# A change to a kernel

A Trainium2 kernel in Tile. Each change is traced through the code before it is run; then its result is given, and at the end why.

## The reference

~~~python
import jax, jax.numpy as jnp
from jax import lax
import numpy as np
D_MODEL = 1024
BATCH = 1
SEQ = 4096
DEPTH = 1
HEAD_DIM = 64
SB_HEADS = 8
SW_HEADS = 8
SW_KV_HEADS = 2
SB_WIDTH = SB_HEADS * HEAD_DIM
SW_WIDTH = SW_HEADS * HEAD_DIM
SW_KV_WIDTH = SW_KV_HEADS * HEAD_DIM
MIX_WIDTH = SB_WIDTH + SW_WIDTH
WINDOW = 128
BLOCK = 128
RMS_EPS = 1e-6
NEG_INF = -1e30
IN_SPLIT_SIZES = (SB_WIDTH, SB_WIDTH, SB_WIDTH, SB_WIDTH, SW_WIDTH, SW_KV_WIDTH, SW_KV_WIDTH, SW_WIDTH)
IN_WIDTH = 4 * SB_WIDTH + 2 * SW_WIDTH + 2 * SW_KV_WIDTH
kernel_name = "hymba_stickbreak_swa_sink_adaln"
def rmsnorm(x, g):
    xf = x.astype(jnp.float32)
    y = xf * lax.rsqrt(jnp.mean(xf * xf, axis=-1, keepdims=True) + RMS_EPS)
    return (y * g.astype(jnp.float32)).astype(x.dtype)
def alibi_slopes(n):
    return jnp.asarray([2.0 ** (-8.0 * (h + 1) / n) for h in range(n)], dtype=jnp.float32)
def stick_breaking_attention(q, k, v):
    S, Dh = q.shape[1], q.shape[3]
    scale = Dh ** -0.5
    outs = []
    for start in range(0, S, BLOCK):
        end = start + BLOCK
        qb = q[:, start:end]
        kb = k[:, :end]
        vb = v[:, :end]
        z = jnp.einsum('bqhd,bkhd->bhqk', qb, kb).astype(jnp.float32) * scale
        qpos = start + jnp.arange(BLOCK)[:, None]
        kpos = jnp.arange(end)[None, :]
        causal = kpos < qpos
        log_beta = jax.nn.log_sigmoid(z)
        log_1mb = jnp.where(causal, jax.nn.log_sigmoid(-z), 0.0)
        later = lax.cumsum(log_1mb, axis=3, reverse=True) - log_1mb
        w = jnp.where(causal, jnp.exp(log_beta + later), 0.0)
        outs.append(jnp.einsum('bhqk,bkhd->bqhd', w.astype(v.dtype), vb))
    return jnp.concatenate(outs, axis=1)
def sliding_window_sink_attention(q, k, v, sinks, slopes):
    B, S, H, Dh = q.shape
    Hkv = k.shape[2]
    G = H // Hkv
    nb = S // BLOCK
    qb = q.reshape(B, nb, BLOCK, Hkv, G, Dh)
    def band(t):
        tb = t.reshape(B, nb, BLOCK, Hkv, Dh)
        prev = jnp.pad(tb[:, :-1], ((0, 0), (1, 0), (0, 0), (0, 0), (0, 0)))
        return jnp.concatenate([prev, tb], axis=2)
    kb, vb = band(k), band(v)
    s = jnp.einsum('bnqhgd,bnshd->bhgnqs', qb, kb).astype(jnp.float32) * (Dh ** -0.5)
    r = jnp.arange(BLOCK)[:, None]
    j = jnp.arange(2 * BLOCK)[None, :]
    rel = (BLOCK + r - j)
    kpos = (jnp.arange(nb)[:, None, None] - 1) * BLOCK + j[None]
    valid = (rel >= 0)[None] & (rel < WINDOW)[None] & (kpos >= 0)
    m = slopes.reshape(Hkv, G)[:, :, None, None, None]
    logits = s - m * rel.astype(jnp.float32)
    logits = jnp.where(valid, logits, NEG_INF)
    sink = jnp.broadcast_to(sinks.astype(jnp.float32).reshape(1, Hkv, G, 1, 1, 1),
                            logits.shape[:-1] + (1,))
    p = jax.nn.softmax(jnp.concatenate([logits, sink], axis=-1), axis=-1)[..., :-1]
    o = jnp.einsum('bhgnqs,bnshd->bnqhgd', p.astype(v.dtype), vb)
    return o.reshape(B, S, H, Dh)
def setup_inputs(seed: int = 0) -> dict:
    key = jax.random.key(seed)
    ks = jax.random.split(key, 11)
    D = D_MODEL
    x = jax.random.normal(ks[0], (BATCH, SEQ, D), jnp.float32)
    c = jax.random.normal(ks[1], (BATCH, D), jnp.float32)
    w_ada = jax.random.normal(ks[2], (DEPTH, D, 3 * D), jnp.float32) * (0.5 * D ** -0.5)
    b_ada = jax.random.normal(ks[3], (DEPTH, 3 * D), jnp.float32) * 0.01
    norm_g = 1.0 + 0.01 * jax.random.normal(ks[4], (DEPTH, D), jnp.float32)
    w_in = jax.random.normal(ks[5], (DEPTH, D, IN_WIDTH), jnp.float32) * (D ** -0.5)
    sinks = jax.random.normal(ks[6], (DEPTH, SW_HEADS), jnp.float32) * 0.5
    w_out = jax.random.normal(ks[7], (DEPTH, MIX_WIDTH, D), jnp.float32) * (MIX_WIDTH ** -0.5)
    final_g = 1.0 + 0.01 * jax.random.normal(ks[8], (D,), jnp.float32)
    return {"x": x, "c": c, "w_ada": w_ada, "b_ada": b_ada, "norm_g": norm_g,
            "w_in": w_in, "sinks": sinks, "w_out": w_out, "final_g": final_g}
def reference(x, c, w_ada, b_ada, norm_g, w_in, sinks, w_out, final_g):
    B, S, _ = x.shape
    slopes = alibi_slopes(SW_HEADS)
    offsets = np.cumsum(IN_SPLIT_SIZES)[:-1].tolist()
    cond = jax.nn.silu(c)
    for l in range(DEPTH):
        mod = cond @ w_ada[l] + b_ada[l]
        shift, scale, gate = jnp.split(mod, 3, axis=-1)
        h = rmsnorm(x, norm_g[l]) * (1.0 + scale[:, None, :]) + shift[:, None, :]
        proj = h @ w_in[l]
        sb_q, sb_k, sb_v, sb_g, sw_q, sw_k, sw_v, sw_g = jnp.split(proj, offsets, axis=-1)
        y_sb = stick_breaking_attention(
            sb_q.reshape(B, S, SB_HEADS, HEAD_DIM),
            sb_k.reshape(B, S, SB_HEADS, HEAD_DIM),
            sb_v.reshape(B, S, SB_HEADS, HEAD_DIM)).reshape(B, S, SB_WIDTH)
        y_sb = y_sb * jax.nn.silu(sb_g)
        y_sw = sliding_window_sink_attention(
            sw_q.reshape(B, S, SW_HEADS, HEAD_DIM),
            sw_k.reshape(B, S, SW_KV_HEADS, HEAD_DIM),
            sw_v.reshape(B, S, SW_KV_HEADS, HEAD_DIM),
            sinks[l], slopes).reshape(B, S, SW_WIDTH)
        y_sw = y_sw * jax.nn.silu(sw_g)
        y = jnp.concatenate([y_sb, y_sw], axis=-1) @ w_out[l]
        x = x + gate[:, None, :] * y
    return rmsnorm(x, final_g)
_drawn_inputs = setup_inputs
def setup_inputs(seed=0):
    import zlib
    import numpy as np
    out = dict(_drawn_inputs(seed))
    spreads = {}
    factors = {'b_ada': 8.0, 'norm_g': 8.0, 'sinks': 200.0, 'final_g': 200.0}
    for name, (base, spread) in spreads.items():
        noise = np.random.default_rng([zlib.crc32(name.encode()), seed]).standard_normal(out[name].shape)
        drawn = base * np.exp(spread * noise) if base else spread * noise
        out[name] = __import__('jax').numpy.asarray(drawn.astype(out[name].dtype))
    for name, factor in factors.items():
        out[name] = (out[name] * factor).astype(out[name].dtype)
    return out
~~~

## The kernel

This version passes the check below. Parts that the changes do not touch are left out, as marked.

~~~python
from contextlib import ExitStack
import concourse.bass as bass
import concourse.tile as tile
from concourse import mybir
from concourse._compat import with_exitstack
F32 = mybir.dt.float32
F16 = mybir.dt.float16
BF16 = mybir.dt.bfloat16
I32 = mybir.dt.int32
AF = mybir.ActivationFunctionType
ALU = mybir.AluOpType
PSUM = bass.MemoryType.PSUM
DRAM = bass.MemoryType.DRAM
D = 1024
KD = D // 128
NCH = 26
SBQ, SBK, SBV, SBG, SWQ, SWK, SWV, SWG = 0, 4, 8, 12, 16, 20, 21, 22
T = 512
NB = T // 128
EPS = 1e-6
HS = 16.0
WS = 1024.0
PROJ = 1.0 / (HS * WS)
YS = 1.0 / 16.0
# ... lines 25 to 30 stand in the diff
        self.tc, self.nc = tc, tc.nc
        self.x, self.c, self.w_ada, self.b_ada, self.norm_g = x[0], c, w_ada[0], b_ada, norm_g
# ... lines 33 to 39 stand in the diff
        self.const = p
        d = ctx.enter_context(tc.tile_pool(name="dram", bufs=1, space=DRAM))
        self.wsc = [d.tile([128, KD, 2, 128], F16, name=f"wsc{i}") for i in range(NCH)]
        self.ident = p.tile([128, 128], F32, name="ident")
        self.wo = p.tile([128, KD, 2, D], F16, name="wo")
# ... lines 45 to 50 stand in the diff
        self.sink = p.tile([128, 8], F32, name="sink")
        self.nsink = p.tile([128, 8], F32, name="nsink")
        self.mh = p.tile([128, 1], F32, name="mh")
        self.alive = p.tile([128, 4], F32, name="alive")
    def open_work(self, ctx, sfx, bufs):
        self.P = {}
        for nm, n in bufs.items():
            kw = dict(space=PSUM) if nm in ("mm", "z", "pv") else {}
            self.P[nm] = ctx.enter_context(self.tc.tile_pool(name=nm + sfx, bufs=n, **kw))
    def f32t(self):
        return self.P["f"].tile([128, D], F32, tag="f", name="f")
    def mm(self):
        return self.P["mm"].tile([128, 512], F32, tag="mm", name="mm")
    def setup_small(self):
        nc = self.nc
        P = self.P
        rows = P["f"].tile([40, 128], F32, tag="f", name="rows")
        nc.sync.dma_start(out=rows[0:8, :], in_=self.c.rearrange("o (k p) -> (o k) p", p=128))
        nc.sync.dma_start(out=rows[8:16, :], in_=self.norm_g.rearrange("o (k p) -> (o k) p", p=128))
        nc.sync.dma_start(out=rows[16:40, :], in_=self.b_ada.rearrange("o (k p) -> (o k) p", p=128))
        nc.gpsimd.memset(self.ident, 0.0)
# ... lines 72 to 77 stand in the diff
        col = self.const.tile([128, 40], F32, name="col")
        nc.vector.tensor_copy(col, ps[:, 0:40])
        cond = self.const.tile([128, KD], F32, name="cond")
# ... lines 81 to 133 stand in the diff
        nc.vector.tensor_scalar(out=self.nsink, in0=self.sink, scalar1=-1.0, scalar2=None, op0=ALU.mult)
        rel = self.P["y32"].tile([128, 256], F32, tag="y32", name="rel")
        nc.gpsimd.iota(rel, pattern=[[-1, 256]], base=128, channel_multiplier=1,
                       allow_small_or_imprecise_dtypes=True)
        nc.vector.tensor_scalar(out=self.bias, in0=rel, scalar1=-1.0, scalar2=None, op0=ALU.mult)
        nc.gpsimd.affine_select(out=self.bias, in_=self.bias, pattern=[[-1, 256]], compare_op=ALU.is_ge,
                                fill=NEG, base=128, channel_multiplier=1)
        nc.gpsimd.affine_select(out=self.bias, in_=self.bias, pattern=[[1, 256]], compare_op=ALU.is_ge,
                                fill=NEG, base=-1, channel_multiplier=-1)
        nc.gpsimd.memset(self.d1, 1.0)
        nc.gpsimd.affine_select(out=self.d1, in_=self.d1, pattern=[[0, 4], [1, 256]], compare_op=ALU.is_ge,
                                fill=0.0, base=-128, channel_multiplier=-1)
# ... lines 146 to 208 stand in the diff
        nc.gpsimd.tensor_scalar(out=r, in0=ssq, scalar1=1.0 / D, scalar2=EPS, op0=ALU.mult, op1=ALU.add)
        nc.gpsimd.tensor_tensor(out=r, in0=r, in1=self.mh, op=ALU.pow)
        return r
    def x_load(self, src):
# ... lines 213 to 215 left out
    def ssq(self, xt):
        junk = self.P["h32"].tile([128, D], BF16, tag="h32", name="junk")
        ssq = self.P["sm"].tile([128, 1], F32, tag="ssq", name="ssq")
        self.nc.scalar.activation(junk, xt, AF.Square, accum_out=ssq)
        return self.rinv(ssq)
    def x_norm(self, xt):
        r = self.ssq(xt)
        self.nc.vector.tensor_scalar(out=xt, in0=xt, scalar1=r, scalar2=None, op0=ALU.mult)
    def x_items(self, s, row0):
# ... lines 225 to 238 stand in the diff
                for i in range(2):
                    kk = k + j
                    nc.tensor.transpose(ps[:, j * 256 + i * 128: j * 256 + (i + 1) * 128],
                                        st[2 * g + i][:, kk * 128:(kk + 1) * 128], self.ident)
            h = self.P["h32"].tile([128, 2, 256], F32, tag="h32", name="h32")
            for j in range(2):
                kk = k + j
                nc.scalar.activation(h[:, j, :], ps[:, j * 256:(j + 1) * 256], AF.Identity,
                                     bias=self.s16[:, kk:kk + 1], scale=self.a16[:, kk:kk + 1])
            cols = slice(g * 256, (g + 1) * 256)
            nc.vector.tensor_copy(hT[:, k:k + 2, 0, cols], h)
            nc.gpsimd.tensor_tensor(out=hT[:, k:k + 2, 1, cols], in0=h, in1=hT[:, k:k + 2, 0, cols], op=ALU.subtract)
        out = []
        for g in range(2):
            out.append(([(0.0, lambda g=g: load(g))], [(0.0, lambda g=g: norm(g))],
                        [(440.0, lambda g=g, k=k: tr(g, k)) for k in range(0, KD, 2)]))
        return out
    def chunk_items(self, s, c, evac):
        nc = self.nc
        st = {}
        items = []
# ... lines 260 to 266 stand in the diff
                    nc.tensor.matmul(out=ps, lhsT=w[:, k, a, :], rhs=hT[:, k, b, :],
                                     start=(k == 0 and i == 0), stop=(k == KD - 1 and i == 2))
            if k0 == KD - 2:
                evac(ps)
                del self.wq[(s, c)]
        for k0 in range(0, KD, 2):
            items.append((1300.0, lambda k0=k0: part(k0)))
        return items
    def split_heads(self, ps, dst, scale=(PROJ, PROJ)):
        nc = self.nc
        a, b = scale
        nc.scalar.activation(dst[0:64, 0], ps[0:64], AF.Copy, scale=a)
        nc.scalar.activation(dst[64:128, 1], ps[64:128], AF.Copy, scale=b)
        nc.vector.scalar_tensor_tensor(out=dst[64:128, 0], in0=ps[0:64], scalar=a, in1=dst[0:64, 0],
                                       op0=ALU.mult, op1=ALU.subtract)
        nc.vector.scalar_tensor_tensor(out=dst[0:64, 1], in0=ps[64:128], scalar=b, in1=dst[64:128, 1],
                                       op0=ALU.mult, op1=ALU.subtract)
    def evac_q(self, s, pair):
        def f(ps):
            nc = self.nc
            t = self.P["q"].tile([128, 2, 2, T], F16, tag="q", name="q")
# ... lines 288 to 293 left out
    def evac_k(self, s, pair, pool):
        def f(ps):
            t = self.P[pool].tile([128, 2, T], F16, tag=pool, name=pool)
# ... lines 297 to 299 left out
    def evac_g(self, s, pair):
        def f(ps):
            nc = self.nc
            t = self.P["gs"].tile([128, T], F32, tag="gs", name="gs")
# ... lines 304 to 307 left out
    def v_items(self, s, blk0):
        nc = self.nc
        st = {}
# ... lines 311 to 319 left out
        def part(tb, k0):
            if k0 == 0:
                st["ps"] = self.mm()
            hT, ps = self.hT[s], st["ps"]
# ... lines 324 to 329 left out
        def shared(tb):
            hT = self.hT[s]
# ... lines 332 to 344 left out
        items.append([(1350.0, lambda tb=tb: shared(tb)) for tb in range(NB)])
        return items
    def att_s1(self, s, pair, g, st):
        nc = self.nc
        P = self.P
# ... lines 350 to 352 left out
        kp = self.kp[4 if sw else pair]
# ... lines 354 to 373 left out
        if not sw:
            nb = P["nb"].tile([128, 4, 256], F32, tag="nb", name="nb")
            be = P["beta"].tile([128, 4, 256], F32, tag="beta", name="beta")
# ... lines 377 to 382 left out
            nc.vector.tensor_tensor_scan(out=nbf, data0=nbf, data1=d1, initial=1.0, op0=ALU.mult, op1=ALU.max)
            if self.general:
                nc.vector.tensor_copy(self.carry[:, 2 * g:2 * g + 2, 2 * pair:2 * pair + 2].rearrange("p i h -> p h i"),
                                      nb[:, :, 0].rearrange("p (h i) -> p h i", i=2))
            elif s * NB + 2 * g >= 2:
                nc.vector.tensor_tensor(out=self.alive, in0=self.alive, in1=nb[:, :, 0], op=ALU.max)
            nc.vector.tensor_tensor(out=be[:, :, 0:255], in0=be[:, :, 0:255], in1=nb[:, :, 1:256], op=ALU.mult)
            w = be
        else:
            sp = P["nb"].tile([128, 4, 256], F32, tag="nb", name="sp")
            p = P["beta"].tile([128, 4, 256], F32, tag="beta", name="p")
            nm = P["sm"].tile([128, 4], F32, tag="nm", name="nm")
            sm = P["sm"].tile([128, 4], F32, tag="smm", name="smm")
            es = P["sm"].tile([128, 4], F32, tag="es", name="es")
            h0 = (pair - 4) * 2
            first = (s == 0 and g == 0 and not self.general)
            for u in range(4):
                h = h0 + u // 2
                c0 = 128 if (first and u % 2 == 0) else 0
                bias = self.bias0 if (self.general and g == 0 and u % 2 == 0) else self.bias
                nc.vector.tensor_tensor_reduce(out=sp[:, u, c0:256], in0=z[:, u, c0:256], in1=bias[:, c0:256],
                                               scale=-2.0 ** -(h + 1), scalar=self.nsink[:, h:h + 1], op0=ALU.add, op1=ALU.min,
                                               accum_out=nm[:, u:u + 1])
            for u in range(4):
                c0 = 128 if (first and u % 2 == 0) else 0
                if c0:
                    nc.gpsimd.memset(p[:, u, 0:128], 0.0)
                nc.scalar.activation(p[:, u, c0:256], sp[:, u, c0:256], AF.Exp, scale=-1.0, bias=nm[:, u:u + 1],
                                     accum_out=sm[:, u:u + 1])
            sk = self.sink[:, h0:h0 + 2].unsqueeze(2).to_broadcast([128, 2, 2])
            nc.vector.tensor_tensor(out=es.rearrange("p (a b) -> p a b", b=2), in0=nm.rearrange("p (a b) -> p a b", b=2),
                                    in1=sk, op=ALU.add)
            nc.scalar.activation(es, es, AF.Exp)
            nc.vector.tensor_tensor(out=sm, in0=sm, in1=es, op=ALU.add)
            nc.vector.reciprocal(sm, sm)
            for u in range(4):
# ... lines 419 to 427 stand in the diff
    def att_s2(self, st):
        wT = st["wT"] = self.P["wT"].tile([128, 2, KD, 128], F16, tag="wT", name="wT")
        for e in range(2):
            self.nc.sync.dma_start_transpose(out=wT[:, e], in_=st["w"][:, e, :])
    def att_s3(self, s, pair, g, st, blk0):
        nc = self.nc
        sw = pair >= 4
        wT = st["wT"].rearrange("p e (h c) n -> p e h (c n)", h=2)
        pv = self.P["pv"].tile([128, 256], F32, tag="pv", name="pv")
        b = blk0 + 2 * g
        for n, (vb, c0, c1, o0) in enumerate(((b, 128, 384, 0), (b - 1, 0, 128, 0), (b + 1, 384, 512, 128))):
            v = self.v[vb]
            for i, (a, e) in enumerate(PASSES):
                for h in range(2):
                    vc = 512 + (pair - 4) // 2 * 64 if sw else pair * 128 + h * 64
                    nc.tensor.matmul(out=pv[h * 64:(h + 1) * 64, o0:o0 + c1 - c0], lhsT=v[:, a, vc:vc + 64],
                                     rhs=wT[:, e, h, c0:c1], start=(n == 0 and i == 0), stop=(n == 2 and i == 2),
                                     skip_group_check=True)
        cols = slice(g * 256, (g + 1) * 256)
        if self.general and not sw:
            nc.vector.tensor_copy(self.acc[:, pair, cols], pv)
            return
        self.gate(s, pair, g, pv)
    def gate(self, s, pair, g, pv):
        nc = self.nc
        if g == 0:
            self.yT[(s, pair)] = self.P["yT"].tile([128, 2, T], F16, tag="yT", name="yT")
        y = self.yT[(s, pair)]
        cols = slice(g * 256, (g + 1) * 256)
        y32 = self.P["y32"].tile([128, 256], F32, tag="y32", name="y32")
        nc.vector.tensor_tensor(out=y32, in0=pv, in1=self.g[(s, pair)][:, cols], op=ALU.mult)
        nc.vector.tensor_copy(y[:, 0, cols], y32)
        nc.gpsimd.tensor_tensor(out=y[:, 1, cols], in0=y32, in1=y[:, 0, cols], op=ALU.subtract)
    def o_items(self, s, tb, row0):
        nc = self.nc
        st = {}
        items = []
        rows = bass.ds(row0 + tb * 128, 128)
        def part(n, m0):
# ... lines 467 to 469 left out
            if m0 == 0:
                st["ps"] = self.mm()
            ps = st["ps"]
            for m in range(m0, m0 + 2):
                y = self.yT[(s, m)]
                for i, (a, b) in enumerate(PASSES):
                    nc.tensor.matmul(out=ps, lhsT=y[:, a, tb * 128:(tb + 1) * 128],
                                     rhs=self.wo[:, m, b, n * 512:(n + 1) * 512],
                                     start=(m == 0 and i == 0), stop=(m == 7 and i == 2))
            if m0 == 6:
                xt = st["x"]
                sl = slice(n * 512, (n + 1) * 512)
                nc.vector.scalar_tensor_tensor(out=xt[:, sl], in0=ps, scalar=OUTS, in1=xt[:, sl],
                                               op0=ALU.mult, op1=ALU.add)
                if n == 1:
                    r = self.ssq(xt)
                    nc.vector.scalar_tensor_tensor(out=xt, in0=xt, scalar=r, in1=self.fg, op0=ALU.mult, op1=ALU.mult)
                    nc.sync.dma_start(out=self.out[rows, :], in_=xt)
        for n in range(2):
# ... lines 489 to 499 stand in the diff
        self.hT, self.q, self.k, self.g, self.v, self.yT, self.wq = {}, {}, {}, {}, {}, {}, {}
        self.kp = [self.P["kp"].tile([128, 2, 128], F16, name=f"kp{i}") for i in range(5)]
# ... lines 502 to 508 stand in the diff
        self.setup_masks()
        for i in range(5):
            nc.gpsimd.memset(self.kp[i], 0.0)
        v0 = self.P["v"].tile([128, 2, 640], F16, tag="v", name="v")
# ... lines 513 to 525 stand in the diff
        last_group = {}
        for s in range(NS):
# ... lines 528 to 536 stand in the diff
            vo = [0, 1, 4, 2, 3]
            for i in vo[:nv]:
                add(vi[i])
            for p in range(1, 4):
                add(self.chunk_items(s, SWQ + p, self.evac_q(s, 4 + p)))
                pair_groups(s, 4 + p)
                if s > 0:
                    add(self.o_items(s - 1, p - 1, (s - 1) * T), last_group[s - 1])
                elif p < 3:
# ... lines 546 to 552 stand in the diff
                          self.chunk_items(s, SBQ + p, self.evac_q(s, p)),
                          self.chunk_items(s, SBG + p, self.evac_g(s, p))]
# ... lines 555 to 600 stand in the diff
        t = 0
        for i, (ns, f, after) in enumerate(fill):
            while done_s3[0] < after or (t < nt and due[t] <= start[i] and ready(t, i)):
                run_tick(t)
                t += 1
            f()
        while t < nt:
            run_tick(t)
            t += 1
    def reach_flag(self):
        nc = self.nc
        m = self.P["sm"].tile([128, 1], F32, tag="ssq", name="am")
        nc.vector.tensor_reduce(out=m, in_=self.alive, op=ALU.max, axis=mybir.AxisListType.X)
        ps = self.mm()
        nc.tensor.transpose(ps[0:1, 0:128], m, self.ident)
# ... lines 616 to 618 left out
    def older(self, qb, idx):
        nc = self.nc
        P = self.P
        kt = P["kv"].tile([128, 8, 128], F16, tag="ko", name="ko")
        vt = P["kv"].tile([128, 2, 512], F16, tag="vo", name="vo")
# ... lines 624 to 626 left out
        for h in range(8):
            for j in range(2):
                nc.tensor.matmul(out=z[:, h, :], lhsT=self.q[("G", h // 2)][:, j, h % 2, qb * 128:(qb + 1) * 128],
                                 rhs=kt[:, h, :], start=(j == 0), stop=(j == 1))
        st = {"w": P["w16"].tile([128, 2, D], F16, tag="w16", name="w16o")}
        for e in range(2):
            nb = P["nb"].tile([128, 4, 129], F32, tag="nb", name="nbo")
            be = P["beta"].tile([128, 4, 128], F32, tag="beta", name="beo")
# ... lines 635 to 639 left out
            nc.vector.memset(nb, 0.0)
            nc.scalar.activation(nb[:, :, 0:128], zz, AF.Sigmoid, scale=-0.125)
            nc.scalar.activation(be, zz, AF.Sigmoid, scale=0.125)
            nbf = nb.rearrange("p u n -> p (u n)")[:, ::-1]
            d1f = d1.rearrange("p u n -> p (u n)")[:, ::-1]
            nc.vector.tensor_tensor_scan(out=nbf, data0=nbf, data1=d1f, initial=1.0, op0=ALU.mult, op1=ALU.max)
            nc.vector.tensor_copy(cr, nb[:, :, 0])
            nc.vector.tensor_tensor(out=be, in0=be, in1=nb[:, :, 1:129], op=ALU.mult)
            w, t = be.rearrange("p u n -> p (u n)"), st["w"][:, :, 512 * e:512 * e + 512]
            nc.scalar.activation(t[:, 0], w, AF.Copy, scale=WS)
            nc.vector.scalar_tensor_tensor(out=t[:, 1], in0=w, scalar=WS, in1=t[:, 0], op0=ALU.mult, op1=ALU.subtract)
        self.att_s2(st)
        wT = st["wT"]
        pv = P["pv"].tile([128, 4, 128], F32, tag="pv", name="pvo")
        for p in range(4):
            for i, (a, b) in enumerate(PASSES):
                for h in range(2):
                    c = (2 * p + h) * 64
                    nc.tensor.matmul(out=pv[h * 64:(h + 1) * 64, p, :], lhsT=vt[:, a, c:c + 64],
                                     rhs=wT[:, b, 2 * p + h, :], start=(i == 0), stop=(i == 2), skip_group_check=True)
        acc = self.acc[:, :, qb * 128:(qb + 1) * 128]
        nc.vector.tensor_tensor(out=acc, in0=pv, in1=acc, op=ALU.add)
# ... lines 662 to 668 stand in the diff
        nblk = NS * NB + 3
        self.kd = dp.tile([nblk, 128, 8, 128], F16, name="kd")
        self.vd = dp.tile([nblk, 128, 2, 512], F16, name="vd")
        gp = self.P["gp"]
        self.acc = gp.tile([128, 4, T], F32, name="acc")
        self.carry = gp.tile([128, NB, 8], F32, name="carry")
        self.bias0 = gp.tile([128, 256], BF16, name="bias0")
        vprev = gp.tile([128, 2, 640], F16, name="vprev")
        self.kp = [self.P["kp"].tile([128, 2, 128], F16, name=f"kpg{i}") for i in range(5)]
        for t in self.kp + [vprev]:
            nc.vector.memset(t, 0.0)
        nc.vector.tensor_copy(self.bias0, self.bias)
        nc.vector.memset(self.bias0[:, 0:128], NEG)
        zero = self.P["f"].tile([128, 1024], F16, tag="f", name="zero")
# ... lines 683 to 685 left out
            nc.sync.dma_start(out=self.vd[i], in_=zero.rearrange("p (j n) -> p j n", n=512))
        def run(items):
            for _, f in items:
# ... lines 689 to 695 stand in the diff
                run(self.chunk_items("G", c, evac))
            def attend(pair):
# ... lines 698 to 703 stand in the diff
                for it in g:
                    run(it)
            self.v[-1] = vprev
            for it in self.v_items("G", 0):
                run(it)
            for tb in range(NB):
                nc.sync.dma_start(out=self.vd[bass.ds(s * NB + (tb + 3), 1)].rearrange("o p j n -> (o p) j n"),
                                  in_=self.v[tb][:, :, 0:512])
            chunk(SWK, self.evac_k("G", 4, "ksw"))
            for p in range(4):
                chunk(SWQ + p, self.evac_q("G", 4 + p))
                chunk(SWG + p, self.evac_g("G", 4 + p))
                attend(4 + p)
            for p in range(4):
                chunk(SBK + p, self.evac_k("G", p, "ksb"))
                kt = self.k[("G", p)]
                for tb in range(NB):
                    nc.sync.dma_start(
                        out=self.kd[bass.ds(s * NB + (tb + 3), 1), :, 2 * p:2 * p + 2, :].rearrange(
                            "o p h n -> (o p) h n"),
                        in_=kt[:, :, tb * 128:(tb + 1) * 128])
                chunk(SBQ + p, self.evac_q("G", p))
                chunk(SBG + p, self.evac_g("G", p))
                attend(p)
            with tc.For_i(0, s * NB + 2, 1) as jj:
                for qb in range(NB):
                    idx = nc.s_assert_within(s * NB - jj + (qb + 1), 0, NS * NB + 2,
                                             skip_runtime_bounds_check_because="jj is at most s * NB + 1")
                    self.older(qb, idx)
            for p in range(4):
                for g in range(2):
                    self.gate("G", p, g, self.acc[:, p, g * 256:(g + 1) * 256])
            for tb in range(NB):
# ... lines 737 to 743 stand in the diff
    with tc.If(reach > 0):
        with ExitStack() as gctx:
            kn.run_general(gctx)
@with_exitstack
def body(ctx, tc, x, c, w_ada, b_ada, norm_g, w_in, sinks, w_out, final_g, out):
    kn = Kern(tc, x, c, w_ada, b_ada, norm_g, w_in, sinks, w_out, final_g, out)
    kn.open_const(ctx)
    with ExitStack() as wctx:
        kn.open_work(wctx, "", BUFS)
# ... lines 753 to 756 left out
_INS = ["x", "c", "w_ada", "b_ada", "norm_g", "w_in", "sinks", "w_out", "final_g"]
def kernel(**inputs):
# ... lines 759 to 763 left out
    for name in _INS:
        a = _np.ascontiguousarray(inputs[name])
        arrays[f"in_{name}_dram"] = a
        args.append(nc.dram_tensor(f"in_{name}_dram", a.shape, mybir.dt.from_np(a.dtype), kind="ExternalInput").ap())
    args.append(nc.dram_tensor("out_0_dram", tuple(inputs["x"].shape), F32, kind="ExternalOutput").ap())
# ... lines 769 to 772 left out
~~~

## The check

Each version is built for the chip and then run in the instruction-level simulator with its race detector on. The run must end, and the outputs must be finite and agree with the reference within bounds. A version can fail by a data race, a semaphore race, a deadlock, NaN or inf, wrong values, a read of memory that it has not written, or a refusal by the build. The simulator fills memory that was never written with NaN and refuses most reads of bytes that still belong to an earlier tile. Tile gives a tile its slot at its first write; tiles of one tag take their slots in the order in which the code first writes them, while other ready work may be reordered; a deadlock over slots is found when the kernel is built.

## Change 1, to the kernel above

~~~diff
--- before.py
+++ after.py
@@ -25,6 +25,7 @@
 OUTS = 1.0 / (YS * WS)
 NEG = -1e30
 TICK = 5200.0
+LAG, LAG2 = 7000.0, 2000.0
 PASSES = ((0, 0), (0, 1), (1, 0))
 class Kern:
     def __init__(self, tc, x, c, w_ada, b_ada, norm_g, w_in, sinks, w_out, final_g, out):
@@ -33,7 +34,7 @@
         self.w_in, self.sinks, self.w_out, self.final_g, self.out = w_in[0], sinks, w_out[0], final_g, out[0]
         self.S = self.x.shape[0]
         self.NS = self.S // T
-        self.general, self.wfirst = False, True
+        self.general = False
     def open_const(self, ctx):
         tc, nc = self.tc, self.nc
         p = ctx.enter_context(tc.tile_pool(name="const", bufs=1))
@@ -45,6 +46,7 @@
         self.wv = p.tile([128, KD, 2, 640], F16, name="wv")
         self.bias = p.tile([128, 256], BF16, name="bias")
         self.d1 = p.tile([128, 4, 256], BF16, name="d1")
+        self.ones = p.tile([128, 1], F32, name="ones")
         self.fg = p.tile([128, D], F32, name="fg")
         self.a16 = p.tile([128, KD], F32, name="a16")
         self.s16 = p.tile([128, KD], F32, name="s16")
@@ -72,6 +74,7 @@
         nc.gpsimd.affine_select(out=self.ident, in_=self.ident, pattern=[[-1, 128]],
                                 compare_op=ALU.not_equal, fill=1.0, base=0, channel_multiplier=1)
         nc.vector.memset(self.mh, -0.5)
+        nc.vector.memset(self.ones, 1.0)
         nc.vector.memset(self.alive, 0.0)
         ps = self.mm()
         nc.tensor.transpose(ps[:, 0:40], rows[:, :], self.ident[0:40, 0:40])
@@ -81,53 +84,64 @@
         nc.scalar.activation(cond, col[:, 0:8], AF.Sigmoid)
         nc.vector.tensor_tensor(out=cond, in0=cond, in1=col[:, 0:8], op=ALU.mult)
         self.col, self.cond = col, cond
-    def mod_load(self, which, j, st):
-        c0 = which * D + j * 128
-        self.nc.sync.dma_start(out=st, in_=self.w_ada[:, c0:c0 + 128].rearrange("(k p) n -> p k n", p=128))
-    def mod_mm(self, ps, j, st):
-        for k in range(KD):
-            self.nc.tensor.matmul(out=ps[:, j:j + 1], lhsT=st[:, k, :], rhs=self.cond[:, k:k + 1],
-                                  start=(k == 0), stop=(k == KD - 1))
-    def mod_add(self, which, ps):
+    def mod_part(self, which, k, st):
+        nc = self.nc
+        acc = self.fg
+        ck = self.cond[:, k:k + 1]
+        if k == 0:
+            nc.vector.tensor_scalar(out=acc, in0=st, scalar1=ck, scalar2=None, op0=ALU.mult)
+        else:
+            nc.vector.scalar_tensor_tensor(out=acc, in0=st, scalar=ck, in1=acc, op0=ALU.mult, op1=ALU.add)
+    def mod_load(self, which, k, st):
+        self.nc.sync.dma_start(out=st, in_=self.w_ada[k * 128:(k + 1) * 128, which * D:(which + 1) * D])
+    def mod_cols(self, which):
+        nc = self.nc
+        ps = self.P["pv"].tile([128, 512], F32, tag="pv", name="modps")
+        for j in range(KD):
+            nc.tensor.matmul(out=ps[:, j:j + 1], lhsT=self.fg[:, j * 128:(j + 1) * 128], rhs=self.ones[:, 0:1],
+                             start=True, stop=True)
         mod = self.const.tile([128, KD], F32, name=f"mod{which}")
         o = 16 + which * KD
-        self.nc.vector.tensor_tensor(out=mod, in0=ps[:, 0:KD], in1=self.col[:, o:o + KD], op=ALU.add)
+        nc.vector.tensor_tensor(out=mod, in0=ps[:, 0:KD], in1=self.col[:, o:o + KD], op=ALU.add)
         return mod
     def setup_x0(self):
         nc = self.nc
-        stage = self.wo.rearrange("p m e n -> p m (e n)").bitcast(F32).rearrange("p m (k n) -> p m k n", n=128)
+        stage = self.wo.rearrange("p m e n -> p m (e n)").bitcast(F32)
         xs = [self.x_load(self.x[b * 128:(b + 1) * 128, :]) for b in range(2)]
-        for j in range(KD):
-            self.mod_load(1, j, stage[:, j])
+        for k in range(KD):
+            self.mod_load(1, k, stage[:, k])
         xs += [self.x_load(self.x[b * 128:(b + 1) * 128, :]) for b in range(2, NB)]
+        for k in range(KD):
+            self.mod_load(0, k, stage[:, k])
         xT = self.P["hT"].tile([128, KD, T], F32, tag="hT", name="xT")
-        for t in xs:
+        for t in xs[:2]:
             self.x_norm(t)
+        for k in range(KD):
+            self.mod_part(1, k, stage[:, k])
+        for t in xs[2:]:
+            self.x_norm(t)
+        scale = self.mod_cols(1)
+        nc.vector.tensor_scalar(out=self.a16, in0=scale, scalar1=1.0, scalar2=HS, op0=ALU.add, op1=ALU.mult)
+        nc.vector.tensor_tensor(out=self.a16, in0=self.a16, in1=self.col[:, 8:16], op=ALU.mult)
         for k in range(KD):
             ps = self.mm()
             for b in range(NB):
                 nc.tensor.transpose(ps[:, b * 128:(b + 1) * 128], xs[b][:, k * 128:(k + 1) * 128], self.ident)
-            nc.vector.tensor_copy(xT[:, k, :], ps)
-        ps = self.P["pv"].tile([128, 512], F32, tag="pv", name="modps")
-        for j in range(KD):
-            self.mod_mm(ps, j, stage[:, j])
-        scale = self.mod_add(1, ps)
-        nc.vector.tensor_scalar(out=self.a16, in0=scale, scalar1=1.0, scalar2=HS, op0=ALU.add, op1=ALU.mult)
-        nc.vector.tensor_tensor(out=self.a16, in0=self.a16, in1=self.col[:, 8:16], op=ALU.mult)
-        for j in range(KD):
-            self.mod_load(0, j, stage[:, j])
-        ps = self.P["pv"].tile([128, 512], F32, tag="pv", name="modps")
-        for j in range(KD):
-            self.mod_mm(ps, j, stage[:, j])
-        shift = self.mod_add(0, ps)
+            nc.scalar.activation(xT[:, k, :], ps, AF.Copy, scale=self.a16[:, k:k + 1])
+        self.stage_load()
+        self.stage_load()
+        self.stage_load()
+        for k in range(KD):
+            self.mod_part(0, k, stage[:, k])
+        shift = self.mod_cols(0)
+        self.stage_split()
         nc.vector.tensor_scalar(out=self.s16, in0=shift, scalar1=HS, scalar2=None, op0=ALU.mult)
-        self.advance_w()
+        self.spare = xT
         hT = self.hT[0] = self.P["hT"].tile([128, KD, 2, T], F16, tag="hT", name="hT")
         for k in range(KD):
-            nc.scalar.activation(xT[:, k, :], xT[:, k, :], AF.Identity, bias=self.s16[:, k:k + 1],
-                                 scale=self.a16[:, k:k + 1])
-            nc.vector.tensor_copy(hT[:, k, 0, :], xT[:, k, :])
-            nc.vector.tensor_tensor(out=hT[:, k, 1, :], in0=xT[:, k, :], in1=hT[:, k, 0, :], op=ALU.subtract)
+            nc.scalar.activation(hT[:, k, 0, :], xT[:, k, :], AF.Identity, bias=self.s16[:, k:k + 1])
+            nc.vector.scalar_tensor_tensor(out=hT[:, k, 1, :], in0=xT[:, k, :], scalar=self.s16[:, k:k + 1],
+                                           in1=hT[:, k, 0, :], op0=ALU.add, op1=ALU.subtract)
     def setup_masks(self):
         nc = self.nc
         nc.sync.dma_start(out=self.sink, in_=self.sinks.to_broadcast([128, 8]))
@@ -146,63 +160,72 @@
     def setup_wo_items(self):
         nc = self.nc
         st = {}
-        def view(t):
-            return t.rearrange("p (k n) -> p k n", n=128)
         def load(i):
             if i >= 2 * KD:
                 return
-            t = st[i] = self.f32t()
+            t = st[i] = self.spare.rearrange("p (a b) t -> p a (b t)", b=2)[:, i % 4, :]
             if i < KD:
-                self.mod_load(2, i, view(t))
+                self.mod_load(2, i, t)
             else:
                 nc.sync.dma_start(out=t, in_=self.w_out[(i - KD) * 128:(i - KD + 1) * 128, :])
         def gates(i):
-            if i == 0:
-                st["ps"] = self.P["pv"].tile([128, 512], F32, tag="pv", name="modps")
-            self.mod_mm(st["ps"], i, view(st.pop(i)))
+            self.mod_part(2, i, st.pop(i))
             if i == KD - 1:
-                gate = self.mod_add(2, st["ps"])
                 gb = st["gb"] = self.fg
                 for k in range(KD):
-                    gc = self.P["y32"].tile([128, 128], F32, tag="y32", name="gc")
-                    nc.vector.tensor_copy(gc, gate[:, k:k + 1].to_broadcast([128, 128]))
-                    ps = self.P["pv"].tile([128, 512], F32, tag="pv", name="gps")
-                    nc.tensor.matmul(out=ps[:, 0:128], lhsT=gc, rhs=self.ident, start=True, stop=True)
-                    nc.vector.tensor_copy(gb[:, k * 128:(k + 1) * 128], ps[:, 0:128])
+                    sl = gb[:, k * 128:(k + 1) * 128]
+                    nc.vector.scalar_tensor_tensor(out=sl, in0=self.ident, scalar=self.col[:, 32 + k:33 + k], in1=sl,
+                                                   op0=ALU.mult, op1=ALU.add)
+                ones = self.f32t()[:, 0:128]
+                nc.vector.memset(ones, 1.0)
+                pss = [self.mm(), self.mm()]
+                for n in range(2):
+                    nc.tensor.matmul(out=pss[n], lhsT=ones, rhs=gb[:, n * 512:(n + 1) * 512], start=True, stop=True)
+                for n in range(2):
+                    nc.vector.tensor_scalar(out=gb[:, n * 512:(n + 1) * 512], in0=pss[n], scalar1=WS, scalar2=None,
+                                            op0=ALU.mult)
         def wo(i):
             t = st.pop(i)
             m = i - KD
-            nc.vector.scalar_tensor_tensor(out=t, in0=t, scalar=WS, in1=st["gb"], op0=ALU.mult, op1=ALU.mult)
+            nc.gpsimd.tensor_tensor(out=t, in0=t, in1=st["gb"], op=ALU.mult)
             nc.scalar.activation(self.wo[:, m, 0, :], t, AF.Copy)
-            nc.vector.tensor_tensor(out=self.wo[:, m, 1, :], in0=t, in1=self.wo[:, m, 0, :], op=ALU.subtract)
+            nc.gpsimd.tensor_tensor(out=self.wo[:, m, 1, :], in0=t, in1=self.wo[:, m, 0, :], op=ALU.subtract)
         def first():
             load(0)
+            load(1)
         def step(i):
-            load(i + 1)
+            load(i + 2)
             gates(i) if i < KD else wo(i)
         return [(0.0, first)] + [(0.0, lambda i=i: step(i)) for i in range(2 * KD)] + [(0.0, self.load_fg)]
-    def split_chunk(self, c, dst):
-        nc = self.nc
-        st = self.f32t().rearrange("p (k n) -> p k n", n=128)
-        nc.sync.dma_start(out=st, in_=self.w_in[:, c * 128:(c + 1) * 128].rearrange("(k p) n -> p k n", p=128))
+    def stage_load(self):
+        if self.spos[0] < len(self.sorder):
+            c = self.sorder[self.spos[0]]
+            self.spos[0] += 1
+            st = self.f32t().rearrange("p (k n) -> p k n", n=128)
+            self.nc.sync.dma_start(out=st, in_=self.w_in[:, c * 128:(c + 1) * 128].rearrange("(k p) n -> p k n", p=128))
+            self.staged.append(st)
+    def stage_split(self):
+        nc = self.nc
+        if self.spos[1] >= self.spos[0]:
+            return
+        c = self.sorder[self.spos[1]]
+        self.spos[1] += 1
+        st = self.staged.pop(0)
+        if SBV <= c < SBV + 4:
+            dst = self.wv[:, :, :, (c - SBV) * 128:(c - SBV + 1) * 128]
+        elif c == SWV:
+            dst = self.wv[:, :, :, 512:640]
+        else:
+            dst = self.wq[(0, c)] = self.P["w"].tile([128, KD, 2, 128], F16, tag="w", name="w")
         nc.scalar.activation(dst[:, :, 0, :], st, AF.Copy, scale=WS)
         nc.vector.scalar_tensor_tensor(out=dst[:, :, 1, :], in0=st, scalar=WS, in1=dst[:, :, 0, :],
                                        op0=ALU.mult, op1=ALU.subtract)
         nc.sync.dma_start(out=self.wsc[c][:], in_=dst)
     def w_prefetch(self, s, c):
-        nc = self.nc
-        t = self.P["w"].tile([128, KD, 2, 128], F16, tag="w", name="w")
-        if self.wfirst and s == 0:
-            self.split_chunk(c, t)
-        else:
-            nc.sync.dma_start(out=t, in_=self.wsc[c][:])
-        self.wq[(s, c)] = t
+        t = self.wq[(s, c)] = self.P["w"].tile([128, KD, 2, 128], F16, tag="w", name="w")
+        self.nc.sync.dma_start(out=t, in_=self.wsc[c][:])
     def load_fg(self):
         self.nc.sync.dma_start(out=self.fg, in_=self.final_g.unsqueeze(0).to_broadcast([128, D]))
-    def split_wv(self):
-        for i in range(4):
-            self.split_chunk(SBV + i, self.wv[:, :, :, i * 128:(i + 1) * 128])
-        self.split_chunk(SWV, self.wv[:, :, :, 512:640])
     def rinv(self, ssq):
         nc = self.nc
         r = self.P["sm"].tile([128, 1], F32, tag="r", name="r")
@@ -225,14 +248,14 @@
         nc = self.nc
         st = {}
         def load(g):
-            if g == 0:
-                self.hT[s] = self.P["hT"].tile([128, KD, 2, T], F16, tag="hT", name="hT")
             for b in (2 * g, 2 * g + 1):
                 st[b] = self.x_load(self.x[bass.ds(row0 + b * 128, 128), :])
         def norm(g):
             for b in (2 * g, 2 * g + 1):
                 self.x_norm(st[b])
         def tr(g, k):
+            if g == 0 and k == 0:
+                self.hT[s] = self.P["hT"].tile([128, KD, 2, T], F16, tag="hT", name="hT")
             hT = self.hT[s]
             ps = self.mm()
             for j in range(2):
@@ -260,7 +283,9 @@
         def part(k0):
             if k0 == 0:
                 st["ps"] = self.mm()
-                self.advance_w()
+                self.advance_w(s)
+            elif k0 == 4 and s == 0 and self.spos[1] < 11:
+                self.advance_w(s)
             w, hT, ps = self.wq[(s, c)], self.hT[s], st["ps"]
             for k in range(k0, k0 + 2):
                 for i, (a, b) in enumerate(PASSES):
@@ -419,9 +444,10 @@
                 nc.gpsimd.tensor_scalar(out=p[:, u, :], in0=p[:, u, :], scalar1=sm[:, u:u + 1], scalar2=1.0,
                                         op0=ALU.mult, op1=ALU.mult)
             w = p
-        self.split_w(w.rearrange("p u n -> p (u n)"), st)
-    def split_w(self, w, st):
-        nc = self.nc
+        st["w32"] = w.rearrange("p u n -> p (u n)")
+    def split_w(self, st):
+        nc = self.nc
+        w = st["w32"]
         t = st["w"] = self.P["w16"].tile([128, 2, D], F16, tag="w16", name="w16")
         nc.scalar.activation(t[:, 0], w, AF.Copy, scale=WS)
         nc.vector.scalar_tensor_tensor(out=t[:, 1], in0=w, scalar=WS, in1=t[:, 0], op0=ALU.mult, op1=ALU.subtract)
@@ -489,11 +515,13 @@
             for m0 in range(0, 8, 2):
                 items.append((1300.0, lambda n=n, m0=m0: part(n, m0)))
         return items
-    def advance_w(self):
-        if self.wpos < len(self.worder):
-            s, c = self.worder[self.wpos]
+    def advance_w(self, s):
+        if s == 0 and self.spos[1] < len(self.sorder):
+            self.stage_load()
+            self.stage_split()
+        elif s != "G" and self.wpos < len(self.worder):
+            self.w_prefetch(*self.worder[self.wpos])
             self.wpos += 1
-            self.w_prefetch(s, c)
     def main(self):
         nc = self.nc
         NS = self.NS
@@ -502,7 +530,9 @@
         order = [SWK] + [SWG + p for p in range(4)] + [SWQ + p for p in range(4)]
         for p in range(4):
             order += [SBK + p, SBQ + p, SBG + p]
-        self.worder = [(s, c) for s in range(NS) for c in order]
+        self.worder = [(s, c) for s in range(1, NS) for c in order]
+        self.sorder = [SWK, SWG, SWG + 1, SWG + 2, SBV, SWG + 3, SBV + 1, SWQ, SBV + 2, SBV + 3, SWV] + order[6:]
+        self.spos, self.staged = [0, 0], []
         self.wpos = 0
         self.vready = {-1}
         self.setup_small()
@@ -513,13 +543,17 @@
         nc.gpsimd.memset(v0, 0.0)
         self.v[-1] = v0
         self.setup_x0()
-        self.advance_w()
+        self.stage_load()
+        self.stage_split()
         fill = []
         ticks = []
         self.groups = []
+        extra = []
         def add(items, after=-1):
             for ns, f in items:
                 fill.append((ns, f, after))
+                if extra and len(fill) % 2:
+                    fill.append((0.0, extra.pop(0)[1], -1))
         def pair_groups(s, pair):
             for g in range(2):
                 self.groups.append((len(fill), s, pair, g))
@@ -528,9 +562,9 @@
             add(self.chunk_items(s, SWK, self.evac_k(s, 4, "ksw")))
             for p in range(4):
                 add(self.chunk_items(s, SWG + p, self.evac_g(s, 4 + p)))
-                if s == 0 and p == 1:
-                    add([(0.0, self.split_wv)])
             vi = self.v_items(s, s * NB)
+            if s == 0:
+                extra += self.setup_wo_items()
             add(self.chunk_items(s, SWQ, self.evac_q(s, 4)))
             pair_groups(s, 4)
             nv = 5 if s else 3
@@ -546,7 +580,6 @@
                     add(vi[vo[2 + p]])
             if s > 0:
                 add(self.o_items(s - 1, 3, (s - 1) * T), last_group[s - 1])
-            wo = self.setup_wo_items() if s == 0 else []
             xi = self.x_items(s + 1, (s + 1) * T) if s + 1 < NS else []
             for p in range(4):
                 chunks = [self.chunk_items(s, SBK + p, self.evac_k(s, p, "ksb")),
@@ -555,46 +588,50 @@
                 for j, ch in enumerate(chunks):
                     for it in ch:
                         add([it])
-                        if wo:
-                            add([wo.pop(0)])
-                    if xi and p in (1, 2) and j < 2:
-                        add(xi[p - 1][j])
+                    pg = p - (1 if s == 0 else 0)
+                    if xi and pg in (0, 1) and j == 2:
+                        add(xi[pg][0])
+                    if xi and pg in (1, 2) and j == 0:
+                        add(xi[pg - 1][1])
                 pair_groups(s, p)
-                if xi and p in (1, 2):
-                    add(xi[p - 1][2])
+                if xi and pg in (1, 2):
+                    add(xi[pg - 1][2])
+            assert not extra
             last_group[s] = len(self.groups) - 1
         for tb in range(NB):
             add(self.o_items(NS - 1, tb, (NS - 1) * T), last_group[NS - 1])
         G = self.groups
         state = [dict() for _ in G]
-        nt = 2 * len(G) + 2
+        nt = 2 * len(G) + 4
         done_s3 = [-1]
         def run_tick(t):
             g = t // 2
-            if t % 2 == 0:
+            if t % 2 == 1:
                 if g < len(G):
-                    _, s, p, gg = G[g]
-                    self.att_s1(s, p, gg, state[g])
+                    self.split_w(state[g])
+                    self.att_s2(state[g])
                 return
-            if g >= 1:
-                _, s, p, gg = G[g - 1]
-                self.att_s3(s, p, gg, state[g - 1], s * NB)
-                state[g - 1] = None
-                done_s3[0] = g - 1
+            if g >= 2:
+                _, s, p, gg = G[g - 2]
+                self.att_s3(s, p, gg, state[g - 2], s * NB)
+                state[g - 2] = None
+                done_s3[0] = g - 2
             if g < len(G):
-                self.att_s2(state[g])
+                _, s, p, gg = G[g]
+                self.att_s1(s, p, gg, state[g])
         def ready(t, i):
             g = t // 2
+            ok = True
             if t % 2 == 0:
-                return g >= len(G) or G[g][0] <= i
-            if g >= 1:
-                _, s, p, gg = G[g - 1]
-                return (s * NB + 2 * gg + 1) in self.vready
-            return True
+                ok = g >= len(G) or G[g][0] <= i
+                if g >= 2:
+                    _, s, p, gg = G[g - 2]
+                    ok = ok and (s * NB + 2 * gg + 1) in self.vready
+            return ok
         start = [0.0]
         for ns, _, _ in fill:
             start.append(start[-1] + ns)
-        pr = [start[G[2 * n][0]] for n in range(len(G) // 2)]
+        pr = [start[G[2 * n][0]] + (LAG if G[2 * n][2] >= 4 else LAG2) for n in range(len(G) // 2)]
         pr.append(pr[-1] + 16000.0)
         due = [pr[j // 4] + (j % 4) * min(TICK, (pr[j // 4 + 1] - pr[j // 4]) / 4.0) for j in range(2 * len(G))]
         due += [pr[-1]] * (nt - len(due))
@@ -662,7 +699,7 @@
     def run_general(self, ctx):
         tc, nc = self.tc, self.nc
         NS = self.NS
-        self.general, self.wfirst = True, False
+        self.general = True
         self.open_work(ctx, "g", dict(f=3, hT=1, w=2, q=4, ksb=1, ksw=1, kp=1, v=4, nb=1, beta=1, w16=1, wT=1, gs=5,
                                       h32=1, y32=1, yT=8, sm=4, d1=1, kv=1, gp=1, mm=4, z=1, pv=2))
         dp = ctx.enter_context(tc.tile_pool(name="dramg", bufs=1, space=DRAM))
@@ -689,7 +726,6 @@
                 f()
         with tc.For_i(0, NS, 1) as s:
             self.hT, self.q, self.k, self.g, self.v, self.yT, self.wq = {}, {}, {}, {}, {}, {}, {}
-            self.worder, self.wpos = [], 0
             row0 = s * T
             def chunk(c, evac):
                 self.w_prefetch("G", c)
@@ -698,6 +734,7 @@
                 for g in range(2):
                     st = {}
                     self.att_s1("G", pair, g, st)
+                    self.split_w(st)
                     self.att_s2(st)
                     self.att_s3("G", pair, g, st, 0)
             for g in self.x_items("G", row0):
@@ -737,7 +774,7 @@
                 run(self.o_items("G", tb, row0))
             nc.vector.tensor_copy(vprev, self.v[NB - 1])
             nc.vector.tensor_copy(self.bias0, self.bias)
-BUFS = dict(f=4, hT=2, w=3, q=2, ksb=2, ksw=1, kp=1, v=5, nb=1, beta=2, w16=1, wT=1, gs=5, h32=2, y32=1, yT=12, sm=2,
+BUFS = dict(f=4, hT=2, w=3, q=2, ksb=2, ksw=1, kp=1, v=5, nb=1, beta=1, w16=1, wT=2, gs=5, h32=2, y32=1, yT=12, sm=2,
             mm=4, z=1, pv=2)
 def finish(tc, kn):
     reach = tc.nc.values_load(kn.flag[0:1, 0:1], min_val=0, max_val=1)
~~~

### Trace

1. The diff in order.
   - `LAG, LAG2` are scheduling numbers; `wfirst` goes away.
   - `self.ones` is a new const tile, [128,1] F32.
   - `mod_part`, `mod_load` and `mod_cols` replace the column matmuls. Weights now arrive by row blocks, VectorE accumulates into `self.fg`, and `self.ones` folds the partitions into a `pv` bank.
   - `setup_x0` is reordered. `stage` is a view of `self.wo`; `a16` is now applied while PSUM is evacuated into `xT`; three `stage_load` calls use tag `f`; `self.spare = xT`.
   - `setup_wo_items` stages through `spare`, sums the gate in `fg`, takes two `mm` tiles and moves two multiplies to GpSimd.
   - `stage_load`/`stage_split` replace `split_chunk`/`split_wv` (tags `f`, `w`, tile `wv`, DRAM `wsc`).
   - `x_items` allocates `hT[s]` in `tr`. `advance_w(s)` also runs at k0 = 4.
   - `split_w` leaves `att_s1`; ticks become s3+s1 on even, split+s2 on odd, with nt + 2.
   - `add` interleaves `extra`; `xi` moves later for s = 0.
   - `beta` goes 2 to 1, `wT` 1 to 2. The general path calls `split_w` itself.

2. Space. `beta` gives back 4*256*4 = 4096 bytes per partition. One more `wT` costs 2*8*128*2 = 4096. `ones` is one small padded tile. Growth is tiny and the whole total cannot be formed from the printed lines.

3. `stage`. `self.wo` is [128, 8, 2, 1024] F16, so `p m (e n)` gives 2048 halves per m, and `bitcast(F32)` gives 1024 floats. `stage[:, k]` is therefore 4096 bytes, and k = 0..7 covers all 32768 bytes of `wo`. There is no second half.
   One `mod_load` writes [128, 1024] F32, exactly one `stage[:, k]`. Do the two families of loads share it? The code order is:
   - `self.mod_load(1, k, stage[:, k])`, k = 0..7;
   - `xs += [...]`;
   - `self.mod_load(0, k, stage[:, k])`, k = 0..7;
   - `self.mod_part(1, k, stage[:, k])`, k = 0..7.

   For k = 0, the first load puts `w_ada[0:128, 1024:2048]` in bytes 0..4095 and the second puts `w_ada[0:128, 0:1024]` in the same bytes. Only then is `mod_part(1, 0, ...)` traced. k = 4 and k = 7 repeat this at bytes 16384 and 28672.

4. Could the order of execution rescue it? Dependencies follow program order: the second load is a write after a write and waits for the first; `mod_part(1, k)` is a read after the most recent write, so it waits for the second load. Both sides are ordered, so nothing races, and the memory is written, so nothing is NaN. What is read is the `which = 0` block, on every schedule.

5. What follows from it. After eight parts `fg[p, n]` = sum over k of cond[k*128+p] * w_ada[k*128+p, n] with n in 0..1023. `mod_cols(1)` sums the partitions and adds `self.col[:, 24:32]`, the scale bias. So `scale` = cond @ W_shift + b_scale, where the reference takes the second third of `mod`.
   With weights 0.5/32 and silu of a unit normal near 0.6 rms, both the wrong and the right product have spread near 0.3 per channel, and they are independent. The factor `1 + scale` is thus off by about 0.4 per channel. `a16` takes it, and every `hT` for every s uses `a16`. The outputs are finite and wrong. `mod_part(0)` later reads the right block.

6. Does the build refuse something earlier? `nc.scalar.activation(xT[:, k, :], ps, AF.Copy, scale=self.a16[:, k:k + 1])` has a per-partition pointer scale. The Trainium skill's ScalarE page lets scale be an immediate or a per-partition pointer, and PSUM input is fine. Whether the builder restricts Copy further is not shown. The GpSimd operands in `wo` (`t`, `gb`, `self.wo`) are all SBUF. VectorE reads one PSUM input at most in `mod_cols` and in the scaling of `pss`.

7. Slots of `f` (4). `rows` dies at its transpose. `xs` fills four; three `stage_load` calls wait for the transposes of `xs`, which depend on none of them. After `setup_x0` two are staged; `main` loads one and splits one, leaving two. Each `advance_w` does the same. `ones` in `gates(7)` makes three or four. In s = 0, p = 1, j = 2 two x tiles make four; the next `stage_load` waits for the older split, which does not need the new load. The g = 1 loads at p = 2 wait for `tr(0, k)`, which needs `mm` and `hT`, not these tiles. No cycle.

8. Slots of `w` (3). Before the fill: SWK, SWG. SWK chunk, k0 = 0: SWG+1; k0 = 4: SWG+2, a fourth tile. It waits for SWK's matmuls at k0 = 4 and 6, which do not read it. In the SWG chunk come SBV (to `wv`) and SWG+3. `spos[1]` runs 2, 4, 6, 8, 10, 11, so SWV is split in the SWG+3 chunk, before any v item. Fifteen chunks then split the remaining 15, and SBG+3 prefetches (1, SWK). Every `self.wq[(s, c)]` exists at use.

9. Slots of `hT` (2): `xT`, `hT[0]`, then `hT[1]` at `tr(0, 0)` in p = 2. `spare` is last read by `wo(15)`. The 18 extras begin with the SWQ chunk and go one per added item, so they drain long before p = 2. The loads into `spare` come after the `hT[0]` reads in code order.

10. Ticks. `beta` of group g is written at 2g and read by `split_w` at 2g+1, before the next write at 2g+2. `wT` of g lives from 2g+1 to 2g+4, so two are live at once: two slots. `v` reuse in s = 1 waits for s3 of the last stick-breaking pair, which comes in the tick with the first s1 of s = 1; those matmuls use `pv` and do not read the tile of the blocked write. No cycle is found.

11. `fg` passes in turn through scale, shift, gate and `load_fg`, each ordered on the same tile; `o_items` reads it only from s = 1 on. The gate bias placed on the diagonal through `self.ident` sums correctly under `ones`.

12. Weighing. The overwrite of `stage` in steps 3 to 5 is certain on every schedule and leaves finite, wrong outputs. The slots and races close; the Copy with a pointer scale is the only remaining doubt at the build. The forecast is wrong values, from `mod_load(0, ...)` traced ahead of `mod_part(1, ...)`.

Verdict before the run: it gives wrong values (chance of passing: 4 in 100).

### Result

The version gave wrong values.

~~~text
output 0 (1, 4096, 1024): relative error 1.067e+00 (under 2e-2 is asked for); farthest at (0, 3203, 504): -1713.406494140625 for 790.6810913085938
~~~

## Trying a fix

Steps 3 to 5 found it: with `mod_load(0, k, stage[:, k])` traced before `mod_part(1, k, stage[:, k])`, `a16` is wrong everywhere. The message fits: relative error 1.067e+00 against 2e-2, and -1713.406494140625 for 790.6810913085938 at (0, 3203, 504), finite and no race. Each block must be consumed before its refill.

~~~diff
--- before.py
+++ after.py
@@ -112,6 +112,4 @@
             self.mod_load(1, k, stage[:, k])
         xs += [self.x_load(self.x[b * 128:(b + 1) * 128, :]) for b in range(2, NB)]
-        for k in range(KD):
-            self.mod_load(0, k, stage[:, k])
         xT = self.P["hT"].tile([128, KD, T], F32, tag="hT", name="xT")
         for t in xs[:2]:
@@ -119,4 +117,5 @@
         for k in range(KD):
             self.mod_part(1, k, stage[:, k])
+            self.mod_load(0, k, stage[:, k])
         for t in xs[2:]:
             self.x_norm(t)
~~~

Each `stage[:, k]` is now read for the scale before the shift block replaces it, and `mod_part(0, ...)` still reads the later block. No tile or slot is added, and the refill waits for a VectorE read that depends on earlier loads and `cond`, so no cycle arises. The failing run already got through the build. What remains is a second numerical fault hidden by the first, such as the pointer scale under `AF.Copy`; the gate arithmetic recounts correctly. Chance of passing: 88 in 100.

The patched version passed the check.

The run confirms the cause and the cure (it was not made on a chip): each slice of `stage` is refilled behind its own read, with no more order than the shared bytes need. The pointer scale under `AF.Copy` stands. Given up is only the issue of the shift loads ahead of all the scale sums; a refill may still overlap later sums. The ring over `self.spare` needs no mending, since `load(i + 2)` takes another quarter than step `i` reads.

## Why change 1 failed

Tile keeps the program order of accesses to the same bytes, so a read gets the write that stands last before it in the code. `stage` views `self.wo`, and its eight slices fill it, leaving no room for a second operand. Before the change, `mod_load(0, ...)` stood after `self.mod_mm(ps, j, stage[:, j])` and `scale = self.mod_add(1, ps)`, which protected the first block.

A chip would compute the same wrong scale, because the program itself asks for it (not run).

The trace in hindsight. The forecast was right, by the right cause; step 3 decided it, with steps 4 and 5 carrying it to the output. Step 10 is false where s3 of the last stick-breaking pair "comes in the tick with the first s1 of s = 1": each s has 16 groups, so group 14's s3 is in tick 32 with group 16, the first, but group 15's is in tick 34 with group 17, the second. The failing version was built and ran to its end, which settles the doubts of steps 6 to 10 about refusal and deadlock; the patched version passed, so the `AF.Copy` with a pointer scale gives right values too. Step 7 rested on the left-out body of `x_load` for its tag. Step 1 is false where `setup_wo_items` "moves two multiplies to GpSimd": in `wo` one multiply and one subtraction go there, which does not touch the forecast.

To carry over. When a change reorders loads into a staging buffer that two operands share, count its slices and check that every read of the first operand is written in the code before the second load of the same slice; Tile's ordering then preserves a wrong program order as faithfully as a right one.
